# A change to a kernel

A Trainium2 kernel in raw Bass. Each change is traced through the code before it is run; then its result is given, and at the end why.

## The inputs

From the reference program:

~~~python
D_MODEL = 1024
BATCH = 1
SEQ = 256
DEPTH = 1
DEC_BATCH = 1
DEC_SEQ = 64
PAST_LEN = 512
CHUNK = 64
HEAD_DIM = 64
MIX_DIM = D_MODEL
ATT_DIM = MIX_DIM // 2
N_HEADS = ATT_DIM // HEAD_DIM
N_KV_HEADS = max(1, N_HEADS // 4)
Q_PER_KV = N_HEADS // N_KV_HEADS
KV_DIM = N_KV_HEADS * HEAD_DIM
CONV_DIM = MIX_DIM - ATT_DIM
CONV_W = 3
WINDOW = 128
WIN_CHUNKS = WINDOW // CHUNK
IN_DIM = ATT_DIM + 2 * KV_DIM + 3 * CONV_DIM
SPLITS = (ATT_DIM, ATT_DIM + KV_DIM, ATT_DIM + 2 * KV_DIM,
          ATT_DIM + 2 * KV_DIM + CONV_DIM, ATT_DIM + 2 * KV_DIM + 2 * CONV_DIM)
N_EXPERTS = 32
TOP_K = 4
D_FF = D_MODEL
SWIGLU_LIMIT = 7.0
SWIGLU_ALPHA = 1.702
ROW_BLOCK = 128
EPS = 1e-6
NEG = -1e30
kernel_name = 'hybrid_swa_sink_shortconv_moe_stream_step'
_drawn_inputs = setup_inputs
def setup_inputs(seed: int = 0) -> dict:
    key = jax.random.key(seed)
    ks = jax.random.split(key, 19)
    win_cache = min(WINDOW, PAST_LEN)
    def nrm(k, shape, scale=1.0):
        return jax.random.normal(k, shape, jnp.float32) * scale
    return {
        'x_prompt': nrm(ks[0], (BATCH, SEQ, D_MODEL)),
        'x_sample': nrm(ks[1], (DEC_BATCH, DEC_SEQ, D_MODEL)),
        'cache_k': nrm(ks[2], (DEPTH, DEC_BATCH, win_cache, N_KV_HEADS, HEAD_DIM)),
        'cache_v': nrm(ks[3], (DEPTH, DEC_BATCH, win_cache, N_KV_HEADS, HEAD_DIM)),
        'state_conv': nrm(ks[4], (DEPTH, DEC_BATCH, CONV_W - 1, CONV_DIM)),
        'norm1_g': 1.0 + nrm(ks[5], (DEPTH, D_MODEL), 0.1),
        'w_in': nrm(ks[6], (DEPTH, D_MODEL, IN_DIM), D_MODEL ** -0.5),
        'q_norm_g': 1.0 + nrm(ks[7], (DEPTH, HEAD_DIM), 0.1),
        'k_norm_g': 1.0 + nrm(ks[8], (DEPTH, HEAD_DIM), 0.1),
        'sinks': nrm(ks[9], (DEPTH, N_HEADS), 1.0),
        'conv_w': nrm(ks[10], (DEPTH, CONV_W, CONV_DIM), CONV_W ** -0.5),
        'w_out': nrm(ks[11], (DEPTH, MIX_DIM, D_MODEL), MIX_DIM ** -0.5),
        'norm2_g': 1.0 + nrm(ks[12], (DEPTH, D_MODEL), 0.1),
        'w_router': nrm(ks[13], (DEPTH, D_MODEL, N_EXPERTS), D_MODEL ** -0.5),
        'b_router': nrm(ks[14], (DEPTH, N_EXPERTS), 0.01),
        'w_gu': nrm(ks[15], (DEPTH, N_EXPERTS, D_MODEL, 2 * D_FF), D_MODEL ** -0.5),
        'b_gu': nrm(ks[16], (DEPTH, N_EXPERTS, 2 * D_FF), 0.01),
        'w_down': nrm(ks[17], (DEPTH, N_EXPERTS, D_FF, D_MODEL), D_FF ** -0.5),
        'b_down': nrm(ks[18], (DEPTH, N_EXPERTS, D_MODEL), 0.01),
    }
def setup_inputs(seed=0):
    import zlib
    import numpy as np
    out = dict(_drawn_inputs(seed))
    spreads = {}
    factors = {'q_norm_g': 2.719, 'sinks': 8.0, 'b_gu': 8.0, 'b_down': 8.0}
    for name, (base, spread) in spreads.items():
        noise = np.random.default_rng([zlib.crc32(name.encode()), seed]).standard_normal(out[name].shape)
        drawn = base * np.exp(spread * noise) if base else spread * noise
        out[name] = __import__('jax').numpy.asarray(drawn.astype(out[name].dtype))
    for name, factor in factors.items():
        out[name] = (out[name] * factor).astype(out[name].dtype)
    return out
~~~

## The kernel

This version passes the check below. Parts that the changes do not touch are left out, as marked.

~~~python
import itertools
from contextlib import ExitStack
import concourse.bass as bass
from concourse import mybir
ALU = mybir.AluOpType
ACT = mybir.ActivationFunctionType
AX = mybir.AxisListType
F32 = mybir.dt.float32
F32R = mybir.dt.float32r
I32 = mybir.dt.int32
P = 128
CHUNK = 64
HEAD_DIM = 64
# ... lines 14 to 17 left out
CAP = 64
NO_LOGIT = 3.0e38
def hybrid_layer_kernel(nc, x_prompt, x_sample, cache_k, cache_v, state_conv, norm1_g, w_in, q_norm_g,
# ... lines 21 to 23 left out
    SEQ, D = x_prompt.shape[1:]
    DEC = x_sample.shape[1]
# ... lines 26 to 29 left out
    ATT = NH * HEAD_DIM
    CONV = conv_w.shape[2]
    CW = conv_w.shape[1]
    WIN = cache_k.shape[2]
    NE = w_router.shape[2]
    FF = w_down.shape[2]
    KT = D // P
    FT = FF // P
    CT = CONV // P
    TOK = SEQ + DEC
    NT = 3
    TT = [(0, P), (P, P), (2 * P, DEC)]
# ... lines 42 to 45 left out
    MIX = (ATT + CONV) // P
    QKV = ATT + 2 * KV
    PAIRS = NE // 2
# ... lines 49 to 58 left out
    with ctx:
        def sb(name, shape, dt=F32):
            return ctx.enter_context(nc.sbuf_tensor(name, shape, dt))
        class Region:
# ... lines 63 to 67 left out
            def put(self, name, *shape, dt=F32, at=None, rows=P):
                size = 4
                for d in shape:
                    size *= d
                at = self.at if at is None else at
                assert at % 32 == 0 and at + size <= self.size, (self.name, name, at + size)
                self.at = at + -(-size // 32) * 32
                return nc.alloc_sbuf_tensor_at(name, [rows, *shape], dt, offset=self.base + at)
        def sem(name):
            return ctx.enter_context(nc.semaphore(name))
        ps = ctx.enter_context(nc.psum_tensor("ps", [P, 8, 512], F32))
        V_G1, V_CONV, V_QG, V_KG = 0, KT, KT + CW * CT, KT + CW * CT + 1
        V_STATE = V_KG + 1
        V_G2 = V_STATE + (CW - 1) * CT
# ... lines 82 to 96 left out
        work_region = Region("work_region", 39936)
        xT = [work_region.put(f"xT{b}", KT, 2 * CAP) for b in range(2)]
        gu_sb = work_region.put("gu_sb", FLAT)
        b_dn = work_region.put("b_dn", D, rows=NE)
        he = work_region.put("he", FT, 2 * CAP)
        y_hi = work_region.put("y_hi", D, dt=F32R)
        y_lo = work_region.put("y_lo", D, dt=F32R)
        oh = work_region.put("oh", NT, 2, CAP)
        ohg = work_region.put("ohg", NT, 2, CAP)
        ohT = work_region.put("ohT", NT * P, dt=F32R)
        gatesT = work_region.put("gatesT", NT * P, rows=NE)
        ge = work_region.put("ge", FT, 2 * CAP, at=8192)
        ue = work_region.put("ue", FT, 2 * CAP)
        he_last = work_region.put("he_last", FT, 2 * CAP, at=0)
        ohT_last = work_region.put("ohT_last", NT * P, dt=F32R, at=32768)
        v_nat = work_region.put("v_nat", NT, KV, at=0)
        k_out = work_region.put("k_out", 2, KV)
# ... lines 114 to 122 stand in the diff
        probsT = work_region.put("probsT", 2, 512, at=28672)
        qk_sq = work_region.put("qk_sq", 1 + QT, TOK, at=32768)
        junk = work_region.put("junk", D, at=28672)
        hT_short = work_region.put("hT_short", KT, DEC, at=16384)
        hT = work_region.put("hT", KT, P, at=8192)
        junk_h = work_region.put("junk_h", D)
        ident = sb("ident", [P, P])
# ... lines 130 to 135 stand in the diff
        u_last = sb("u_last", [P, 2, CT, CW - 1])
        sink_row = sb("sink_row", [P, NH])
        sink = sb("sink", [P, NH // 2])
        b_rt = sb("b_rt", [P, NE])
        b_guT = sb("b_guT", [P, 2 * FT, NE])
        x = sb("x", [P, NT, D])
        hn = sb("hn", [P, NT, D])
        ckT = sb("ckT", [P, P])
# ... lines 144 to 148 left out
        st = sb("st", [P, 4, NT])
# ... lines 150 to 162 left out
        x_in = [sem(f"x_in{t}") for t in range(2)]
        wqkv_in, wch_in, wb_in, wo_in = sem("wqkv_in"), sem("wch_in"), sem("wb_in"), sem("wo_in")
        first_marked = sem("first_marked")
        b_down_in, sink_in, router_in = sem("b_down_in"), sem("sink_in"), sem("router_in")
        vec_in, bias_in, ck_in, cv_in = (sem(n) for n in ("vec_in", "bias_in", "ck_in", "cv_in"))
        chunk_in = [sem(f"chunk_in{q}") for q in range(RING)]
        chunk_used = sem("chunk_used")
        kv_stored = sem("kv_stored")
        y_stored = sem("y_stored")
        zeroed, consts, eps_set, heads_set = sem("zeroed"), sem("consts"), sem("eps_set"), sem("heads_set")
        router_set, conv_pad = sem("router_set"), sem("conv_pad")
        x_sumsq, x_std, x_rstd, x_scaled = (sem(n) for n in ("x_sumsq", "x_std", "x_rstd", "x_scaled"))
        vec_turned, vec_ready = sem("vec_turned"), sem("vec_ready")
        bias_turned, bias_ready = sem("bias_turned"), sem("bias_ready")
        x_turned, xnT_ready = sem("x_turned"), sem("xnT_ready")
        qk_done, qk_squared, head_ss, head_std, head_rstd, qk_ready = (sem(n) for n in (
            "qk_done", "qk_squared", "head_ss", "head_std", "head_rstd", "qk_ready"))
        v_done, v_ready = sem("v_done"), sem("v_ready")
        u_kept, conv_stored, wo_used = sem("u_kept"), sem("conv_stored"), sem("wo_used")
        bch_done, c_copied, u_ready, cv_step, conv_mixed = (sem(n) for n in (
            "bch_done", "c_copied", "u_ready", "cv_step", "conv_mixed"))
        sink_set, scores_done, smx_step, smx_neg, exp_done, probs_ready = (sem(n) for n in (
            "sink_set", "scores_done", "smx_step", "smx_neg", "exp_done", "probs_ready"))
        probs_turned, probsT_ready, att_done, att_mixed = (sem(n) for n in (
            "probs_turned", "probsT_ready", "att_done", "att_mixed"))
        k_turned, k_out_ready, u_turned, u_out_ready = (sem(n) for n in (
            "k_turned", "k_out_ready", "u_turned", "u_out_ready"))
# ... lines 190 to 195 stand in the diff
        counts_ready = sem("counts_ready")
        rows_moved, round_set = sem("rows_moved"), sem("round_set")
        gates_turned, gatesT_ready = sem("gates_turned"), sem("gatesT_ready")
        oh_ready, ohg_step, ohg_ready, oh_turned, gate_ready, ohT_ready = (sem(n) for n in (
            "oh_ready", "ohg_step", "ohg_ready", "oh_turned", "gate_ready", "ohT_ready"))
        gathered, xT_front, xT_back = sem("gathered"), sem("xT_front"), sem("xT_back")
        hn_padded, x_padded = sem("hn_padded"), sem("x_padded")
        last_in, front_down, front_yh, front_yl, front_added = (sem(n) for n in (
            "last_in", "front_down", "front_yh", "front_yl", "front_added"))
        g_copied, u_copied, gu_turned = sem("g_copied"), sem("u_copied"), sem("gu_turned")
        g_biased, g_ready, u_biased, u_clipped, sig_ready, gs_ready, he_ready = (sem(n) for n in (
            "g_biased", "g_ready", "u_biased", "u_clipped", "sig_ready", "gs_ready", "he_ready"))
        yh_ready, yl_ready = sem("yh_ready"), sem("yl_ready")
        scattered, last_but_one, added, y_ready = (sem(n) for n in ("scattered", "last_but_one", "added", "y_ready"))
# ... lines 210 to 216 left out
        PT = ps[:, 0:2, :]
        AO = ps[:, 2, 0:256]
        KO = ps[:, 2, 256:512].rearrange("p (a n) -> p a n", a=2)
# ... lines 220 to 226 stand in the diff
        TURNED = ps[:, 0:2, :].rearrange("p a (k t) -> p (a k) t", t=P)
        TURNED_SHORT = ps[:, 0, :].rearrange("p (k t) -> p k t", t=DEC)
        TURNED_HALF = [ps[:, bank, :].rearrange("p (k t) -> p k t", t=P) for bank in (1, 0)]
        def gu_banks(j):
            return ps[:, 0:4, :] if j == 0 else ps[:, 4:8, :]
        def by_feature(banks):
            return banks.rearrange("p a n -> p (a n)").rearrange("p (a f c) -> p a f c", a=2, c=2 * CAP)
        def gathered_banks(j):
            first = 4 if j < 2 else 2
            return ps[:, first:first + 2, :].rearrange("p a n -> p (a n)").rearrange("p (k c) -> p k c", c=2 * CAP)
# ... lines 237 to 290 left out
        def _(sp):
# ... lines 292 to 321 left out
            for a, arrived in ((0, chunk_in), (1, None)):
                for n in (ALL - 2, ALL - 1):
                    e, c = ORDER[n]
                    part = slice(a * D, (a + 1) * D)
# ... lines 326 to 329 left out
            sp.dma_start(out_rows[:, :, HALF:D], x[:, 0:2, HALF:D]).then_inc(y_stored, 16)
            sp.wait_ge(added, ADDED_LATE + NT + 3)
            sp.dma_start(y_sample[0][:, HALF:D], x[0:DEC, 2, HALF:D]).then_inc(y_stored, 16)
# ... lines 333 to 344 left out
            sp.wait_ge(kv_stored, 6 * 16)
            sp.wait_ge(conv_stored, 2 * 16)
        @block.gpsimd
        def _(pool):
            pool.memset(ident[:, :], 0.0).then_inc(zeroed, 1)
# ... lines 350 to 355 left out
            pool.iota(row_ids[:, :], pattern=[[1, CAP]], base=1, channel_multiplier=0,
# ... lines 357 to 359 left out
            pool.memset(hn[DEC:P, NT - 1, :], 0.0).then_inc(hn_padded, 1)
# ... lines 361 to 364 left out
            pool.dma_start(rows_of(new_k_sample)[0:roll, :], ck_nat[DEC:WIN, :]).then_inc(kv_stored, 16)
            pool.wait_ge(cv_in, 16)
            pool.dma_start(rows_of(new_v_sample)[0:roll, :], cv_nat[DEC:WIN, :]).then_inc(kv_stored, 16)
# ... lines 368 to 374 stand in the diff
            pool.dma_start(rows_of(new_k_prompt), k_out[:, 0, :]).then_inc(kv_stored, 16)
            pool.dma_start(rows_of(new_k_sample)[roll:WIN, :], k_out[0:DEC, 1, :]).then_inc(kv_stored, 16)
            pool.wait_ge(counts_ready, 2)
            pool.dma_start(b_dn[:, :], b_down[0]).then_inc(b_down_in, 16)
            pool.wait_ge(u_out_ready, 2)
# ... lines 380 to 382 left out
        def _(pe):
            mm = nc.tensor.matmul
            pe.wait_ge(consts, 3)
            for t, (_, n) in enumerate(TT):
# ... lines 387 to 392 left out
                if t == 0:
                    pe.wait_ge(vec_in, 16 * 8)
                    nc.tensor.transpose(ps[:, B_VEC, 0:NV], vec_rows[:, :], ident[0:NV, 0:NV]).then_inc(vec_turned, 1)
                    pe.wait_ge(ck_in, 16)
                    nc.tensor.transpose(ps[:, B_VEC, P:2 * P], ck_nat[:, :], ident[:, :]).then_inc(vec_turned, 1)
# ... lines 398 to 403 left out
            pe.wait_ge(xnT_ready, len(TT) + 2)
# ... lines 405 to 490 left out
            def turn_keys():
                pe.wait_ge(v_ready, 2)
                nc.tensor.transpose(KO[:, 0, :], kT[:, SEQ - WIN:SEQ], ident[:, :])
                nc.tensor.transpose(KO[0:DEC, 1, :], kT[:, SEQ:TOK], ident[:, :]).then_inc(k_turned, 1)
            for n in range(3 * CT):
                j, part = n // 3, n % 3
# ... lines 497 to 524 left out
            def project_out(t, half, tiles=range(MIX)):
                t0, n = TT[t]
                for j in tiles:
                    last = mm(ps[0:n, OUT_BANK[t][half], :], mixT[:, j, t0:t0 + n],
                              w_o[:, j, half * HALF:(half + 1) * HALF], start=(j == 0), stop=(j == MIX - 1))
                    if j == MIX - 1:
                        last.then_inc(out_done, 1)
                    elif t == 1 and half == 1 and j % 2 == 1:
                        last.then_inc(wo_used, 1)
            def project_short():
                t0, n = TT[NT - 1]
                for j in range(MIX):
                    both = [mm(OUT_LAST[half], mixT[:, j, t0:t0 + n], w_o[:, j, half * HALF:(half + 1) * HALF],
                               start=(j == 0), stop=(j == MIX - 1)) for half in range(2)]
                for last in both:
                    last.then_inc(out_done, 1)
            def turn_h(t, out, tiles=range(KT)):
                _, n = TT[t]
# ... lines 543 to 554 stand in the diff
                mm(RK[:, 1, :], ones[:, :], sel[:, 0, :], start=False, stop=True, skip_group_check=True
                   ).then_inc(ranked, 1)
                for t in (0, 2):
                    mm(RK_LAST[:, 0, :], ones[:, :], sel[:, t, :], start=(t == 0), stop=False, skip_group_check=True)
            def ranks_last():
                pe.wait_ge(sel_ready, NT)
                mm(RK_LAST[:, 0, :], before[:, :], sel[:, 1, :], start=False, stop=True, skip_group_check=True
                   ).then_inc(ranked, 1)
                for t in range(NT):
# ... lines 564 to 572 stand in the diff
                                  start=(t == 0 and k % (KT // 2) == 0), stop=(t == tiles[-1]), skip_group_check=True)
                return last
            pe.wait_ge(att_mixed, NCH)
            pe.wait_ge(conv_mixed, CT)
            project_out(0, 0)
            project_out(0, 1)
            project_short()
            pe.wait_ge(h_ready, 2)
# ... lines 581 to 612 stand in the diff
                for s in range(2):
                    for j in range(CT):
                        last = nc.tensor.transpose(ps[0:CW - 1, 6 + s, j * P:(j + 1) * P], u_last[:, s, j, :],
                                                   ident[:, :])
                last.then_inc(u_turned, 1)
            def turn_gates():
                pe.wait_ge(rank_ready, 1)
                for t in range(NT):
                    last = nc.tensor.transpose(GT[:, t * P:(t + 1) * P], gates[:, t, :], ident[:, :])
# ... lines 622 to 648 left out
            def turn_gu(told, banks):
                for part, copied in enumerate((g_copied, u_copied)):
                    pe.wait_ge(copied, told)
# ... lines 652 to 655 left out
            def turn_oh(told):
                pe.wait_ge(ohg_ready, told)
# ... lines 658 to 661 left out
            def scatter(j, u):
                t, half = u // 2, u % 2
                cols = slice(half * HALF, (half + 1) * HALF)
                for y in (y_hi, y_lo):
                    last = mm(ps[:, half, :], ohT[:, t * P:(t + 1) * P], y[:, cols],
                              start=(y is y_hi), stop=(y is y_lo and j != BIASED), skip_group_check=True)
                if j == BIASED:
                    last = mm(ps[:, half, :], gatesT[:, t * P:(t + 1) * P], b_dn[:, cols], start=False, stop=True,
                              skip_group_check=True)
                last.then_inc(scattered, 1)
            def keep_left():
                pe.wait_ge(added, 2 * NT * (PAIRS - 2))
                pe.wait_ge(u_biased, PAIRS)
                pe.wait_ge(x_padded, 1)
                for t in range(NT):
                    mm(ps[:, LAST_BANK[2 * t], :], ident[:, :], x[:, t, 0:HALF], start=True, stop=False,
                       skip_group_check=True)
            for j in range(PAIRS):
                pe.wait_ge(xT_front, j + 1)
                if j >= 2:
                    pe.wait_ge(u_biased, j)
                for k in range(GUC):
                    if k == (KT // 2 if j == 0 else 0):
                        pe.wait_ge(xT_back, j + 1)
                    gate_up(j, k)
                    if k == 3 and j == 0:
# ... lines 688 to 693 stand in the diff
                    if k in (1, 3, 5) and j >= 2:
                        if k == 1:
                            pe.wait_ge(ohT_ready, j - 1)
# ... lines 697 to 704 left out
                    if k in (3, 5) and j + 1 < PAIRS:
# ... lines 706 to 709 left out
                        gather(j + 1, (k - 3) // 2).then_inc(gathered, 1)
                if j == 0:
                    continue
                pe.wait_ge(he_ready, j)
                if j + 1 < PAIRS:
                    pe.wait_ge(xT_front, j + 2)
                    pe.wait_ge(xT_back, j + 2)
# ... lines 717 to 754 left out
            pe.wait_ge(he_ready, PAIRS)
# ... lines 756 to 775 left out
            def again(n, e):
                pe.wait_ge(added, n * 2 * NT + ADDED_LATE)
                pe.wait_ge(oh_ready, n + PAIRS)
                for half in range(2):
                    gather(PAIRS, half, experts=1).then_inc(gathered, 1)
                turn_oh(n + PAIRS)
                pe.wait_ge(xT_front, n + PAIRS)
                pe.wait_ge(xT_back, n + PAIRS)
# ... lines 784 to 791 left out
                pe.wait_ge(he_ready, n + PAIRS)
# ... lines 793 to 813 left out
        def _(act):
            A = nc.scalar.activation
            rows = vec_rows
            act.dma_start(rows[V_G1:V_G1 + KT, :], norm1_g.rearrange("l (k p) -> (l k) p", p=P)).then_inc(vec_in, 16)
# ... lines 818 to 825 left out
            act.dma_start(rows[V_G2:NV, :], norm2_g.rearrange("l (k p) -> (l k) p", p=P)).then_inc(vec_in, 16)
            act.dma_start(ck_nat[:, :], cache_k[0, 0].rearrange("t h d -> t (h d)")).then_inc(ck_in, 16)
            act.dma_start(cv_nat[:, :], cache_v[0, 0].rearrange("t h d -> t (h d)")).then_inc(cv_in, 16)
            act.dma_start(sink_row[:, :], sinks.to_broadcast([P, NH])).then_inc(sink_in, 16)
            act.wait_ge(eps_set, 1)
            for t, (_, n) in enumerate(TT):
# ... lines 832 to 834 left out
                A(junk[0:n, :], x[0:n, t, :], ACT.Square, accum_out=st[0:n, 0, t:t + 1]).then_inc(x_sumsq, 1)
# ... lines 836 to 838 left out
            def square_head(i):
                act.wait_ge(qk_done, i + 1)
                A(qk_sq[:, i, :], ps[:, QK_BANK[i], 0:TOK], ACT.Square).then_inc(qk_squared, 1)
# ... lines 842 to 845 left out
            for i in range(1 + QT):
                square_head(i)
                if i == 0:
                    act.wait_ge(bias_turned, 1)
                    nc.scalar.copy(b_guT[:, :, :].rearrange("p f e -> p (f e)"), ps[:, 6, :]).then_inc(bias_ready, 1)
# ... lines 851 to 853 left out
            nc.scalar.copy(v_nat[:, 0:2, :].rearrange("p t n -> p (t n)"), ps[:, V_BANK, 0:2 * P]).then_inc(v_ready, 1)
            nc.scalar.copy(v_nat[0:DEC, 2, :], ps[0:DEC, V_BANK, 2 * P:3 * P]).then_inc(v_ready, 1)
            root_head(QT)
            def exps(c):
                off, n = key_window(c)
                act.wait_ge(smx_neg, 2 * (c + 1))
                for b in range(4):
                    A(probs[:, b, off:off + n], SC[:, b, off:off + n], ACT.Exp, bias=smx[:, 2, b:b + 1],
                      scale=HEAD_DIM ** -0.5, accum_out=smx[:, 4, b:b + 1]).then_inc(exp_done, 1)
                A(smx[:, 5, :], smx[:, 3, :], ACT.Exp).then_inc(exp_done, 1)
# ... lines 864 to 873 left out
            for n in range(3 * CT):
                if n % 3 == 0:
# ... lines 876 to 878 left out
                    nc.scalar.copy(c_sb[:, :], ps[:, BCH_BANK[0], 0:TOK]).then_inc(c_copied, 1)
# ... lines 880 to 884 left out
                elif n == 1:
                    act.wait_ge(k_turned, 1)
                    nc.scalar.copy(k_out[:, 0, :], KO[:, 0, :]).then_inc(k_out_ready, 1)
                    nc.scalar.copy(k_out[0:DEC, 1, :], KO[0:DEC, 1, :]).then_inc(k_out_ready, 1)
            act.wait_ge(u_ready, CT)
            for s, at in enumerate((SEQ, UW - (CW - 1))):
                nc.scalar.copy(u_last[:, s, :, :], uT[:, :, at:at + CW - 1]).then_inc(u_kept, 1)
            def square_h(t):
                _, n = TT[t]
                nth = NTH_TILE.index(t)
                act.wait_ge(h_ready, 2 * (nth + 1))
                if nth:
                    act.wait_ge(h_sumsq, nth)
                A(junk_h[0:n, :], x[0:n, t, :], ACT.Square, accum_out=st[0:n, 0, t:t + 1]).then_inc(h_sumsq, 1)
            def root_h(t):
                _, n = TT[t]
# ... lines 901 to 927 stand in the diff
                act.wait_ge(g_ready, told)
                A(xT[j % 2][:, :, :], ge[:, :, :], ACT.Sigmoid, scale=ALPHA).then_inc(sig_ready, 1)
            def scale_y(told, rows):
# ... lines 931 to 938 stand in the diff
                    act.wait_ge(gates_turned, 1)
                    nc.scalar.copy(gatesT[:, :], GT).then_inc(gatesT_ready, 1)
                    act.wait_ge(u_turned, 1)
                    for s in range(2):
                        nc.scalar.copy(u_out[:, s, :], ps[0:CW - 1, 6 + s, :]).then_inc(u_out_ready, 1)
                if j >= 1:
                    sigmoid(j, j - 1)
                if j >= 2:
# ... lines 947 to 956 stand in the diff
                copy_g(gu_banks(j))
            sigmoid(PAIRS, PAIRS - 1)
            act.wait_ge(chunk_used, used_up_to(NE - 3, CH - 1))
# ... lines 960 to 964 left out
            A(y_hi[:, 0:HALF], Y_LAST[:, 0, :], ACT.Copy, scale=gate_row[:, 0:1]).then_inc(front_yh, 1)
            act.wait_ge(chunk_used, ALL)
            A(y_hi[:, HALF:D], Y_LAST[:, 1, :], ACT.Copy, scale=gate_row[:, 0:1]).then_inc(yh_ready, 1)
            for t, (_, n) in enumerate(TT):
                act.wait_ge(scattered, 2 * NT * (PAIRS - 2) + t + 1)
                nc.scalar.copy(x[0:n, t, 0:HALF], ps[0:n, LAST_BANK[2 * t], :]).then_inc(front_added, 1)
            act.wait_ge(front_added, 2)
            act.dma_start(y_prompt[0].rearrange("(t p) d -> p t d", p=P)[:, :, 0:HALF], x[:, 0:2, 0:HALF]
                          ).then_inc(y_stored, 16)
            act.wait_ge(front_added, 3)
# ... lines 975 to 981 stand in the diff
                act.wait_ge(chunk_used, n * CH + ALL)
                scale_y(n + PAIRS, Y)
            further_rounds(act, again)
        @block.vector
        def _(dve):
# ... lines 987 to 989 left out
            V.memset(head_ones[:, :], 0.0).then_inc(heads_set, 1)
            dve.wait_ge(heads_set, 1)
# ... lines 992 to 997 stand in the diff
            V.memset(uT[:, :, 0:CW - 1], 0.0).then_inc(conv_pad, 1)
            for t, (_, n) in enumerate(TT):
                dve.wait_ge(x_std, t + 1)
                V.reciprocal(st[0:n, 2, t:t + 1], st[0:n, 1, t:t + 1]).then_inc(x_rstd, 1)
                dve.wait_ge(x_rstd, t + 1)
                V.tensor_scalar(hn[0:n, t, :], x[0:n, t, :], st[0:n, 2, t:t + 1], None, ALU.mult
                                ).then_inc(x_scaled, 1)
            dve.wait_ge(vec_turned, 2)
            V.tensor_copy(vec[:, :], ps[:, B_VEC, 0:NV]).then_inc(vec_ready, 1)
            V.tensor_copy(ckT[:, :], ps[:, B_VEC, P:2 * P]).then_inc(vec_ready, 1)
            dve.wait_ge(vec_ready, 1)
            for t, (t0, n) in enumerate(TT):
# ... lines 1010 to 1016 left out
            V.tensor_copy(uT[:, :, SEQ + CW - 1:SEQ + 2 * (CW - 1)],
                          vec[:, V_STATE:V_G2].rearrange("p (r c) -> p c r", r=CW - 1)).then_inc(conv_pad, 1)
            for i in range(1 + QT):
# ... lines 1020 to 1022 left out
                if i == 0:
                    V.scalar_tensor_tensor(out=kT[:, :], in0=ps[:, QK_BANK[i], 0:TOK], scalar=vec[:, V_KG:V_KG + 1],
                                           in1=qk_sq[:, i, :], op0=ALU.mult, op1=ALU.mult).then_inc(qk_ready, 1)
# ... lines 1026 to 1040 left out
            def softmax(c):
# ... lines 1042 to 1048 left out
                V.scalar_tensor_tensor(out=smx[:, 1, :], in0=smx[:, 0, :], scalar=HEAD_DIM ** -0.5, in1=sink[:, :],
                                       op0=ALU.mult, op1=ALU.max).then_inc(smx_step, 1)
                dve.wait_ge(smx_step, S + 2)
                V.tensor_scalar(smx[:, 2, :], smx[:, 1, :], -1.0, None, ALU.mult).then_inc(smx_neg, 1)
# ... lines 1053 to 1058 left out
                V.tensor_tensor(probs[:, :, off:off + n], probs[:, :, off:off + n],
                                smx[:, 7, :].unsqueeze(2).to_broadcast([P, 4, n]), ALU.mult).then_inc(probs_ready, 1)
            def convolve(j):
# ... lines 1062 to 1076 left out
                V.tensor_scalar(cv[:, :], uT[:, j, 0:W], tap(0), None, ALU.mult).then_inc(cv_step, 1)
                dve.wait_ge(cv_step, 3 * j + 2)
                V.scalar_tensor_tensor(out=cv[:, :], in0=uT[:, j, 1:1 + W], scalar=tap(1), in1=cv[:, :],
                                       op0=ALU.mult, op1=ALU.add).then_inc(cv_step, 1)
                dve.wait_ge(cv_step, 3 * j + 3)
                V.scalar_tensor_tensor(out=cv[:, :], in0=uT[:, j, 2:2 + W], scalar=tap(2), in1=cv[:, :],
                                       op0=ALU.mult, op1=ALU.add).then_inc(rows_moved, 1)
# ... lines 1084 to 1102 left out
            def add_h(t, half):
                _, n = TT[t]
                cols = slice(half * HALF, (half + 1) * HALF)
                dve.wait_ge(out_done, (1, 5, 4)[t] + (half if t < 2 else 0))
                out = ps[0:n, OUT_BANK[t][half], :] if t < 2 else OUT_LAST[half]
                V.tensor_tensor(x[0:n, t, cols], out, x[0:n, t, cols], ALU.add).then_inc(h_ready, 1)
            def invert_h(t):
# ... lines 1110 to 1120 stand in the diff
                ins.then_inc(route, 1)
                dve.wait_ge(route, n_route[0])
            def choose(t):
                _, n = TT[t]
                nth = NTH_TILE.index(t)
                dve.wait_ge(logits_done, nth + 1)
                dve.wait_ge(h_rstd, nth + 1)
                then(V.scalar_tensor_tensor(out=lg[0:n, t, :], in0=LG[t][0:n, :], scalar=st[0:n, 2, t:t + 1],
                                            in1=b_rt[0:n, :], op0=ALU.mult, op1=ALU.add))
# ... lines 1130 to 1133 left out
                V.tensor_scalar(neg_top[0:n, t:t + 1], top8[0:n, t, 0:1], -1.0, None, ALU.mult).then_inc(top_ready, 1)
                dve.wait_ge(sel_ready, nth + 1)
            def rank_tiles(tiles, src, told):
                dve.wait_ge(ranked, told)
                then(V.scalar_tensor_tensor(out=rank[:, tiles, :], in0=src, scalar=1.0, in1=sel[:, tiles, :],
                                            op0=ALU.add, op1=ALU.mult))
                n = len(range(NT)[tiles])
                return V.tensor_tensor(oh[:, tiles, :, :],
# ... lines 1142 to 1148 stand in the diff
            add_h(0, 1)
# ... lines 1150 to 1167 stand in the diff
                then(V.tensor_reduce(gsum[:, :], gates[:, :, :], AX.X, ALU.add))
                then(V.memset(gsum[DEC:P, 2:3], 1.0))
                then(V.reciprocal(gsum[:, :], gsum[:, :]))
                then(V.tensor_tensor(gates[:, :, :], gates[:, :, :],
                                     gsum[:, :].unsqueeze(2).to_broadcast([P, NT, NE]), ALU.mult))
# ... lines 1173 to 1178 left out
            def mark(e, experts=2):
                return V.tensor_tensor(
                    oh[:, :, 0:experts, :],
                    row_ids[:, :].unsqueeze(1).unsqueeze(1).to_broadcast([P, NT, experts, CAP]),
                    rank[:, :, bass.ds(e, experts)].unsqueeze(3).to_broadcast([P, NT, experts, CAP]), ALU.is_equal)
            def mark_gates(told, e, experts=2):
                V.tensor_tensor(
                    ohg[:, :, 0:experts, :],
                    row_ids[:, :].unsqueeze(1).unsqueeze(1).to_broadcast([P, NT, experts, CAP]),
                    rank[:, :, bass.ds(e, experts)].unsqueeze(3).to_broadcast([P, NT, experts, CAP]), ALU.is_equal
                    ).then_inc(ohg_step, 1)
                dve.wait_ge(ohg_step, told)
                V.tensor_tensor(ohg[:, :, 0:experts, :], ohg[:, :, 0:experts, :],
                                gates[:, :, bass.ds(e, experts)].unsqueeze(3).to_broadcast([P, NT, experts, CAP]),
                                ALU.mult).then_inc(ohg_ready, 1)
            def split_ohT(told, to):
# ... lines 1195 to 1203 stand in the diff
                each = 2 * CAP // experts
                def biased(part, to):
                    to_e = to[:, :, :].rearrange("p f (s c) -> p f s c", c=each)
                    bias = b_guT[:, part * FT:(part + 1) * FT, bass.ds(e, experts)].unsqueeze(3)
                    return V.tensor_tensor(to_e,
                                           by_feature(banks)[:, part, :, :].rearrange("p f (s c) -> p f s c", c=each),
                                           bias.to_broadcast([P, FT, experts, each]), ALU.add)
                dve.wait_ge(gu_turned, 2 * told - 1)
                biased(0, ge).then_inc(g_biased, 1)
                dve.wait_ge(g_biased, told)
                V.tensor_scalar(ge[:, :, :], ge[:, :, :], LIMIT, None, ALU.min).then_inc(g_ready, 1)
                dve.wait_ge(gu_turned, 2 * told)
                biased(1, ue).then_inc(u_biased, 1)
                dve.wait_ge(u_biased, told)
                V.tensor_scalar(ue[:, :, :], ue[:, :, :], LIMIT, -LIMIT, ALU.min, ALU.max).then_inc(u_clipped, 1)
            def hidden(told, j, to=he):
                sg = xT[j % 2]
                dve.wait_ge(sig_ready, told)
                V.tensor_tensor(sg[:, :, :], ge[:, :, :], sg[:, :, :], ALU.mult).then_inc(gs_ready, 1)
                dve.wait_ge(u_clipped, told)
                dve.wait_ge(gs_ready, told)
                V.scalar_tensor_tensor(out=to[:, :, :], in0=ue[:, :, :], scalar=1.0, in1=sg[:, :, :],
                                       op0=ALU.add, op1=ALU.mult).then_inc(he_ready, 1)
            def split_yl(told, rows):
                dve.wait_ge(yh_ready, told)
                V.scalar_tensor_tensor(out=y_lo[:, :], in0=rows.rearrange("p a n -> p (a n)"),
                                       scalar=gate_row[:, 0:1], in1=y_hi[:, :],
                                       op0=ALU.mult, op1=ALU.subtract).then_inc(yl_ready, 1)
            def add_rows(base, u, bank):
                t, half = u // 2, u % 2
                _, m = TT[t]
                cols = slice(half * HALF, (half + 1) * HALF)
# ... lines 1236 to 1242 stand in the diff
                    mark(2 * j + 2).then_inc(oh_ready, 1)
                if j == 0:
                    finish_routing()
# ... lines 1246 to 1251 left out
                        dve.wait_ge(chunk_used, used_up_to(2 * j - 3, CH - 1))
                    hidden(j, j - 1)
                if j >= 2:
# ... lines 1255 to 1266 stand in the diff
                    mark_gates(j, 2 * j - 2)
                dve.wait_ge(chunk_used, used_up_to(2 * j + 1, GUC - 1))
                if j >= 1:
                    dve.wait_ge(he_ready, j)
# ... lines 1271 to 1288 left out
            for half in range(2):
                dve.wait_ge((front_yh, yh_ready)[half], (1, PAIRS)[half])
                cols = slice(half * HALF, (half + 1) * HALF)
                V.scalar_tensor_tensor(out=y_lo[:, cols], in0=Y_LAST[:, half, :], scalar=gate_row[:, 0:1],
                                       in1=y_hi[:, cols], op0=ALU.mult, op1=ALU.subtract
                                       ).then_inc((front_yl, yl_ready)[half], 1)
            for t, (_, n) in enumerate(TT):
                dve.wait_ge(scattered, 2 * NT * (PAIRS - 2) + NT + t + 1)
                V.tensor_tensor(x[0:n, t, HALF:D], ps[0:n, LAST_BANK[2 * t + 1], :], x[0:n, t, HALF:D], ALU.add
                                ).then_inc(added, 1)
            def next_round(q):
                V.tensor_scalar(row_ids[:, :], row_ids[:, :], float(CAP), None, ALU.add).then_inc(round_set, 1)
                dve.wait_ge(round_set, q)
                V.memset(smx[:, 0, 2:3], 0.0)
            def again(n, e):
                dve.wait_ge(added, n * 2 * NT + ADDED_LATE)
# ... lines 1305 to 1311 stand in the diff
                gate_and_up(n + PAIRS, gu_banks(PAIRS), e, 1)
                hidden(n + PAIRS, PAIRS)
                dve.wait_ge(gate_ready, n + PAIRS)
# ... lines 1315 to 1319 left out
_INS = ['x_prompt', 'x_sample', 'cache_k', 'cache_v', 'state_conv', 'norm1_g', 'w_in', 'q_norm_g', 'k_norm_g',
        'sinks', 'conv_w', 'w_out', 'norm2_g', 'w_router', 'b_router', 'w_gu', 'b_gu', 'w_down', 'b_down']
# ... lines 1322 to 1340 left out
~~~

## The check

Each version is built for the chip and then run in the instruction-level simulator with its race detector on. The run must end, and the outputs must be finite and agree with the reference within bounds. A version can fail by a data race, a semaphore race, a deadlock, NaN or inf, wrong values, a read of memory that it has not written, or a refusal by the build. The simulator fills memory that was never written with NaN and refuses most reads of bytes that still belong to an earlier tile. The race detector takes semaphore waits and drains, with what follows from them, as order. Queue order serves between TensorE's matmuls and transposes, except in the row-tile case below; on another engine it does not order a compute instruction's write after an earlier compute instruction's read, whatever the distance. It also counts as data races, when nothing orders them, two engines on one PSUM bank and 32-partition quadrant, reads included; two matmuls from different row tiles of one tiling mode into one bank and quadrant; and two Pool instructions in which different Q7 cores both read or both write the same 16 partitions, the cores being counted from each operand's start partition. A wait on an engine's compute instruction covers its earlier compute instructions. Most reads of SBUF or PSUM bytes last written under another tensor's name are refused, padding included.

## Change 1, to the kernel above

~~~diff
--- before.py
+++ after.py
@@ -114,9 +114,9 @@
         ck_nat = work_region.put("ck_nat", KV)
         cv_nat = work_region.put("cv_nat", KV)
         vec_rows = work_region.put("vec_rows", P, rows=NV)
-        g2 = work_region.put("g2", D, at=4096)
         xnT = work_region.put("xnT", KT, TOK, at=8192)
         w_rt = work_region.put("w_rt", KT, NE)
+        lg_parts = work_region.put("lg_parts", P)
         qT = work_region.put("qT", NCH, NH // NKV, CHUNK, at=20480)
         kT = work_region.put("kT", TOK)
         c_sb = work_region.put("c_sb", TOK)
@@ -130,6 +130,7 @@
         ones = sb("ones", [P, P])
         before = sb("before", [P, P])
         head_ones = sb("head_ones", [P, P])
+        fold = sb("fold", [P, NE])
         row_ids = sb("row_ids", [P, CAP])
         eps = sb("eps", [P, 1])
         vec = sb("vec", [P, NV])
@@ -190,6 +191,7 @@
         out_done, h_ready, h_sumsq, h_std, h_rstd, hn_ready = (sem(n) for n in (
             "out_done", "h_ready", "h_sumsq", "h_std", "h_rstd", "hn_ready"))
         h_turned, hT_ready, logits_done = sem("h_turned"), sem("hT_ready"), sem("logits_done")
+        fold_set, parts_done, parts_copied = sem("fold_set"), sem("parts_done"), sem("parts_copied")
         router_scaled, counted = sem("router_scaled"), sem("counted")
         route, top_ready, gexp_done, sel_ready, ranked, rank_ready = (sem(n) for n in (
             "route", "top_ready", "gexp_done", "sel_ready", "ranked", "rank_ready"))
@@ -220,7 +222,8 @@
         OUT_BANK = [(3, 4), (5, 6)]
         OUT_LAST = [ps[0:DEC, 7, :], ps[DEC:2 * DEC, 2, :]]
         NTH_TILE = (0, 2, 1)
-        LG = [ps[:, bank, 0:NE] for bank in (3, 5, 4)]
+        LG_PARTS = [ps[:, bank, 0:P] for bank in (3, 6, 4)]
+        LG = [ps[:, bank, P:P + NE] for bank in (3, 6, 4)]
         RK = ps[:, 7, 0:2 * NE].rearrange("p (t e) -> p t e", t=2)
         RK_LAST = ps[:, 2, 0:NE].unsqueeze(1)
         COUNTS = ps[:, 7, 2 * NE:3 * NE]
@@ -368,7 +371,6 @@
             pool.wait_ge(v_ready, 2)
             pool.dma_start(w_rt[:, :, :], w_router.rearrange("l (k p) e -> p (l k) e", p=P)).then_inc(router_in, 16)
             pool.dma_start(b_rt[:, :], b_router.to_broadcast([P, NE])).then_inc(router_in, 16)
-            pool.dma_start(g2[:, :], norm2_g.to_broadcast([P, D])).then_inc(router_in, 16)
             pool.dma_start(rows_of(new_v_prompt), v_nat[:, 1, :]).then_inc(kv_stored, 16)
             pool.dma_start(rows_of(new_v_sample)[roll:WIN, :], v_nat[0:DEC, 2, :]).then_inc(kv_stored, 16)
             pool.wait_ge(k_out_ready, 2)
@@ -543,12 +545,18 @@
                 for i, k in enumerate(tiles):
                     last = nc.tensor.transpose(out[:, i, :], x[0:n, t, k * P:(k + 1) * P], ident[0:n, 0:n])
                 last.then_inc(h_turned, 1)
+            def logit_parts(t):
+                _, n = TT[t]
+                for k in range(KT):
+                    q = k % 4
+                    last = mm(LG_PARTS[t][q * NE:(q + 1) * NE, 0:n], w_rt[:, k, :],
+                              (hT_short if t == NT - 1 else hT)[:, k, 0:n], start=(k < 4), stop=(k >= 4))
+                    if k >= 4:
+                        last.then_inc(parts_done, 1)
             def logits(t):
                 _, n = TT[t]
-                for k in range(KT):
-                    last = mm(LG[t][0:n, :], (hT_short if t == NT - 1 else hT)[:, k, 0:n], w_rt[:, k, :],
-                              start=(k == 0), stop=(k == KT - 1))
-                last.then_inc(logits_done, 1)
+                pe.wait_ge(parts_copied, NTH_TILE.index(t) + 1)
+                mm(LG[t][0:n, :], lg_parts[:, 0:n], fold[:, :], start=True, stop=True).then_inc(logits_done, 1)
             def ranks_first():
                 pe.wait_ge(sel_ready, 2)
                 mm(RK[:, :, :], before[:, :], sel[:, 0:NT:2, :], start=True, stop=False, skip_group_check=True)
@@ -564,9 +572,9 @@
                     last = mm(COUNTS, ones[:, :], sel[:, t, :], start=(t == 0), stop=(t == NT - 1),
                               skip_group_check=True)
                 last.then_inc(counted, 1)
-            def gather(j, half, tiles=range(NT), experts=2):
+            def gather(j, half, tiles=range(NT), experts=2, some=slice(None)):
                 out = gathered_banks(j)
-                for k in range(half * KT // 2, (half + 1) * KT // 2):
+                for k in range(half * KT // 2, (half + 1) * KT // 2)[some]:
                     for t in tiles:
                         last = mm(out[:, k, 0:experts * CAP], hn[:, t, k * P:(k + 1) * P],
                                   oh[:, t, 0:experts, :].rearrange("p s c -> p (s c)"),
@@ -581,32 +589,40 @@
             turn_h(0, TURNED)
             project_out(1, 0, range(MIX // 2))
             pe.wait_ge(router_scaled, 1)
+            pe.wait_ge(fold_set, 4)
             pe.wait_ge(hT_ready, 1)
+            logit_parts(0)
+            project_out(1, 0, range(MIX // 2, MIX - 2))
             logits(0)
-            project_out(1, 0, range(MIX // 2, MIX))
+            project_out(1, 0, range(MIX - 2, MIX))
             pe.wait_ge(h_ready, 4)
             turn_h(2, TURNED_SHORT)
-            project_out(1, 1, range(MIX // 2))
+            project_out(1, 1, range(2))
             pe.wait_ge(hT_ready, 2)
+            logit_parts(2)
+            project_out(1, 1, range(2, MIX // 2))
             logits(2)
             pe.wait_ge(h_ready, 5)
             turn_h(1, TURNED_HALF[0], range(KT // 2))
-            project_out(1, 1, range(MIX // 2, MIX))
+            project_out(1, 1, range(MIX // 2, MIX - 1))
             ranks_first()
-            pe.wait_ge(h_ready, 6)
-            turn_h(1, TURNED_HALF[1], range(KT // 2, KT))
-            pe.wait_ge(hT_ready, 4)
-            logits(1)
+            project_out(1, 1, range(MIX - 1, MIX))
             pe.wait_ge(first_marked, 1)
             pe.wait_ge(hn_padded, 1)
             pe.wait_ge(hn_ready, 2)
-            gather(0, 0, (0, 2))
+            gather(0, 0, (0, 2), some=slice(0, 2))
+            pe.wait_ge(h_ready, 6)
+            turn_h(1, TURNED_HALF[1], range(KT // 2, KT))
+            gather(0, 0, (0, 2), some=slice(2, 4))
+            pe.wait_ge(hT_ready, 4)
+            logit_parts(1)
+            gather(0, 1, (0, 2), some=slice(0, 2))
+            logits(1)
+            gather(0, 1, (0, 2), some=slice(2, 4))
             ranks_last()
-            gather(0, 1, (0, 2))
             pe.wait_ge(oh_ready, 1)
             pe.wait_ge(hn_ready, NT)
-            for half in range(2):
-                gather(0, half, (1,)).then_inc(gathered, 1)
+            gather(0, 0, (1,)).then_inc(gathered, 1)
             def turn_u():
                 pe.wait_ge(u_kept, 2)
                 pe.wait_ge(gatesT_ready, 1)
@@ -688,6 +704,7 @@
                         turn_u()
                     if k == 1:
                         if j == 0:
+                            gather(0, 1, (1,)).then_inc(gathered, 1)
                             turn_gates()
                         if j == 1:
                             turn_gu(1, gu_banks(0))
@@ -901,27 +918,39 @@
                 act.wait_ge(h_sumsq, NTH_TILE.index(t) + 1)
                 A(st[0:n, 1, t:t + 1], st[0:n, 0, t:t + 1], ACT.Sqrt, bias=eps[0:n, :], scale=1.0 / D
                   ).then_inc(h_std, 1)
+            def scale_h(t):
+                _, n = TT[t]
+                act.wait_ge(h_rstd, NTH_TILE.index(t) + 1)
+                A(hn[0:n, t, :], x[0:n, t, :], ACT.Copy, scale=st[0:n, 2, t:t + 1]).then_inc(hn_ready, 1)
+            def copy_parts(t):
+                _, n = TT[t]
+                nth = NTH_TILE.index(t)
+                act.wait_ge(parts_done, 4 * (nth + 1))
+                if nth:
+                    act.wait_ge(logits_done, nth)
+                nc.scalar.copy(lg_parts[:, 0:n], LG_PARTS[t][:, 0:n]).then_inc(parts_copied, 1)
             square_h(0)
             act.wait_ge(h_turned, 1)
             nc.scalar.copy(hT[:, :, :], TURNED).then_inc(hT_ready, 1)
             root_h(0)
+            scale_h(0)
+            copy_parts(0)
             square_h(2)
             root_h(2)
             act.wait_ge(h_turned, 2)
             nc.scalar.copy(hT_short[:, :, :], TURNED_SHORT).then_inc(hT_ready, 1)
-            act.wait_ge(logits_done, 1)
-            for half in range(2):
-                act.wait_ge(h_turned, 3 + half)
-                nc.scalar.copy(hT[:, half * KT // 2:(half + 1) * KT // 2, :], TURNED_HALF[half]).then_inc(hT_ready, 1)
+            scale_h(2)
+            copy_parts(2)
+            act.wait_ge(h_turned, 3)
+            nc.scalar.copy(hT[:, 0:KT // 2, :], TURNED_HALF[0]).then_inc(hT_ready, 1)
             square_h(1)
+            copy_parts(1)
             root_h(1)
+            scale_h(1)
             def exp_gates():
                 act.wait_ge(top_ready, NT)
                 for t, (_, n) in enumerate(TT):
                     A(gates[0:n, t, :], lg[0:n, t, :], ACT.Exp, bias=neg_top[0:n, t:t + 1]).then_inc(gexp_done, 1)
-            def copy_xT(told, j):
-                act.wait_ge(gathered, 2 * told - 1)
-                nc.scalar.copy(xT[j % 2][:, 0:KT // 2, :], gathered_banks(j)[:, 0:KT // 2, :]).then_inc(xT_front, 1)
             def copy_g(banks):
                 nc.scalar.copy(gu_sb[:, 0:FF], banks[:, 0:2, :].rearrange("p a n -> p (a n)")).then_inc(g_copied, 1)
             def sigmoid(told, j):
@@ -931,8 +960,6 @@
                 act.wait_ge(gate_ready, told)
                 A(y_hi[:, :], rows.rearrange("p a n -> p (a n)"), ACT.Copy, scale=gate_row[:, 0:1]
                   ).then_inc(yh_ready, 1)
-            act.wait_ge(kv_stored, 6 * 16)
-            copy_xT(1, 0)
             exp_gates()
             for j in range(PAIRS):
                 if j == 0:
@@ -947,10 +974,6 @@
                     act.wait_ge(chunk_used, used_up_to(2 * j - 3, CH - 1))
                     act.wait_ge(scattered, 2 * NT * (j - 2))
                     scale_y(j - 1, Y)
-                if j + 1 < PAIRS:
-                    if j >= 1:
-                        act.wait_ge(he_ready, j)
-                    copy_xT(j + 2, j + 1)
                 act.wait_ge(chunk_used, used_up_to(2 * j + 1, GUC - 1))
                 if j >= 1:
                     act.wait_ge(he_ready, j)
@@ -975,7 +998,6 @@
             act.dma_start(y_sample[0][:, 0:HALF], x[0:DEC, 2, 0:HALF]).then_inc(y_stored, 16)
             def again(n, e):
                 act.wait_ge(scattered, n * 2 * NT + 2 * NT * (PAIRS - 2))
-                copy_xT(n + PAIRS, PAIRS)
                 act.wait_ge(chunk_used, n * CH + ALL - DNC)
                 copy_g(gu_banks(PAIRS))
                 sigmoid(n + PAIRS, PAIRS)
@@ -992,6 +1014,9 @@
             for g in range(2):
                 half = slice(g * HEAD_DIM, (g + 1) * HEAD_DIM)
                 V.memset(head_ones[half, half], 1.0).then_inc(heads_set, 1)
+            for q in range(P // NE):
+                part = slice(q * NE, (q + 1) * NE)
+                V.tensor_copy(fold[part, :], ident[part, part]).then_inc(fold_set, 1)
             V.memset(gates[DEC:P, NT - 1, :], 0.0).then_inc(router_set, 1)
             V.memset(sel[DEC:P, NT - 1, :], 0.0).then_inc(router_set, 1)
             V.memset(top4[:, :, :], NO_LOGIT).then_inc(router_set, 1)
@@ -1110,11 +1135,6 @@
                 _, n = TT[t]
                 dve.wait_ge(h_std, NTH_TILE.index(t) + 1)
                 V.reciprocal(st[0:n, 2, t:t + 1], st[0:n, 1, t:t + 1]).then_inc(h_rstd, 1)
-            def norm_h(t):
-                _, n = TT[t]
-                dve.wait_ge(h_rstd, NTH_TILE.index(t) + 1)
-                V.scalar_tensor_tensor(out=hn[0:n, t, :], in0=x[0:n, t, :], scalar=st[0:n, 2, t:t + 1],
-                                       in1=g2[0:n, :], op0=ALU.mult, op1=ALU.mult).then_inc(hn_ready, 1)
             n_route = [0]
             def then(ins):
                 n_route[0] += 1
@@ -1142,7 +1162,7 @@
                                        row_ids[:, :].unsqueeze(1).unsqueeze(1).to_broadcast([P, n, 2, CAP]),
                                        rank[:, tiles, 0:2].unsqueeze(3).to_broadcast([P, n, 2, CAP]), ALU.is_equal)
             dve.wait_ge(router_set, 3)
-            dve.wait_ge(router_in, 48)
+            dve.wait_ge(router_in, 32)
             V.tensor_tensor(w_rt[:, :, :], w_rt[:, :, :],
                             vec[:, V_G2:NV].unsqueeze(2).to_broadcast([P, KT, NE]), ALU.mult).then_inc(router_scaled, 1)
             add_h(0, 0)
@@ -1150,18 +1170,17 @@
             add_h(2, 0)
             add_h(2, 1)
             invert_h(0)
-            norm_h(0)
             choose(0)
             add_h(1, 0)
             invert_h(2)
-            norm_h(2)
             choose(2)
+            rank_tiles(slice(0, NT, 2), RK[:, :, :], 1).then_inc(first_marked, 1)
             add_h(1, 1)
-            rank_tiles(slice(0, NT, 2), RK[:, :, :], 1).then_inc(first_marked, 1)
+            dve.wait_ge(h_turned, 4)
+            V.tensor_copy(hT[:, KT // 2:KT, :], TURNED_HALF[1]).then_inc(hT_ready, 1)
             invert_h(1)
             choose(1)
             rank_tiles(slice(1, 2), RK_LAST[:, :, :], 2).then_inc(oh_ready, 1)
-            norm_h(1)
             def finish_routing():
                 dve.wait_ge(gexp_done, NT)
                 then(V.tensor_tensor(gates[:, :, :], gates[:, :, :], sel[:, :, :], ALU.mult))
@@ -1195,9 +1214,13 @@
                 dve.wait_ge(oh_turned, told)
                 V.tensor_reduce(gate_row[:, :], OT[:, 0:NT * P], AX.X, ALU.add).then_inc(gate_ready, 1)
                 V.tensor_scalar(to[:, :], OT[:, 0:NT * P], 0.0, None, ALU.is_gt).then_inc(ohT_ready, 1)
-            def copy_xT(told, j):
-                dve.wait_ge(gathered, 2 * told)
-                V.tensor_copy(xT[j % 2][:, KT // 2:KT, :], gathered_banks(j)[:, KT // 2:KT, :]).then_inc(xT_back, 1)
+            def copy_xT(told, j, half):
+                tiles = slice(half * KT // 2, (half + 1) * KT // 2)
+                gain = vec[:, V_G2 + half * KT // 2:V_G2 + (half + 1) * KT // 2].unsqueeze(2)
+                dve.wait_ge(gathered, 2 * told - 1 + half)
+                V.tensor_tensor(xT[j % 2][:, tiles, :], gathered_banks(j)[:, tiles, :],
+                                gain.to_broadcast([P, KT // 2, 2 * CAP]), ALU.mult
+                                ).then_inc((xT_front, xT_back)[half], 1)
             def copy_u(banks):
                 V.tensor_copy(gu_sb[:, FF:FLAT], banks[:, 2:4, :].rearrange("p a n -> p (a n)")).then_inc(u_copied, 1)
             def gate_and_up(told, banks, e, experts=2):
@@ -1236,7 +1259,8 @@
                 dve.wait_ge(scattered, base + u + 1)
                 V.tensor_tensor(x[0:m, t, cols], ps[0:m, bank, :], x[0:m, t, cols], ALU.add).then_inc(added, 1)
             dve.wait_ge(kv_stored, 6 * 16)
-            copy_xT(1, 0)
+            copy_xT(1, 0, 0)
+            copy_xT(1, 0, 1)
             for j in range(PAIRS):
                 if j + 1 < PAIRS:
                     dve.wait_ge(gathered, 2 * (j + 1))
@@ -1255,12 +1279,13 @@
                     dve.wait_ge(gate_ready, j - 1)
                     dve.wait_ge(scattered, 2 * NT * (j - 2))
                     split_yl(j - 1, Y)
-                    for u in range(2 * NT):
+                for u in range(2 * NT):
+                    if j >= 2:
                         add_rows(2 * NT * (j - 2), u, u % 2)
-                if j + 1 < PAIRS:
-                    if j >= 1:
-                        dve.wait_ge(he_ready, j)
-                    copy_xT(j + 2, j + 1)
+                    if u in (3, 5) and j + 1 < PAIRS:
+                        if j >= 1:
+                            dve.wait_ge(he_ready, j)
+                        copy_xT(j + 2, j + 1, (u - 3) // 2)
                 if j >= 1:
                     if j >= 2:
                         dve.wait_ge(oh_turned, j - 1)
@@ -1305,7 +1330,8 @@
                 dve.wait_ge(oh_turned, n + PAIRS - 1)
                 mark(e, 1).then_inc(oh_ready, 1)
                 mark_gates(n + PAIRS, e, 1)
-                copy_xT(n + PAIRS, PAIRS)
+                for half in range(2):
+                    copy_xT(n + PAIRS, PAIRS, half)
                 split_ohT(n + PAIRS, ohT)
                 dve.wait_ge(chunk_used, n * CH + ALL - DNC)
                 copy_u(gu_banks(PAIRS))
~~~

### Trace

1. Inventory, in diff order.
 - `g2` goes; `lg_parts` [P,128] follows `w_rt` in work_region.
 - `fold` [P,32] and semaphores `fold_set`, `parts_done`, `parts_copied` are new.
 - `LG` moves to columns 128:160 of banks 3, 6, 4; `LG_PARTS` takes columns 0:128.
 - The Pool load of g2 goes; `router_in` is awaited at 32.
 - PE: `logit_parts`, folding `logits`, `gather(..., some=)`, new interleaving; the last gather moves into the pair loop at k=1.
 - ACT: `scale_h`, `copy_parts`; `copy_xT` goes with its waits on kv_stored and he_ready.
 - DVE: fold copies, second-half `hT` copy, both `copy_xT` halves with the norm2 gain, placed at u=3 and u=5; `norm_h` goes.

2. Space. `xnT` covers 8192 to 18432 (8*320*4), `w_rt` ends at 19456, `lg_parts` at 19968, and `qT` starts at 20480. Later `b_dn` (16384 to 20480) covers lg_parts. Its DMA waits `counts_ready` 2; the counts need sel of all three tiles, hence `logits(1)`, the last reader. No clash.

3. Do four column groups in one bank destroy each other's sums? For k=0..3, start=True writes partitions 0:32, 32:64, 64:96, 96:128; k=4..7 add to them. The Trainium skill's PSUM page gives the cleared zone as bank × written quadrants, so each start clears only its own. `parts_done` rises by 4 per tile, matching 4, 8, 12. The fold matmul starts in the same bank at columns 128:160 and clears bits, not data, after `parts_copied`. Arithmetic: fold[32q+i, i]=1 sums the four partials. Correct.

4. Bank occupancy. Bank 3 is free after h_ready 2. Bank 4, for tile 2, is likewise free. Bank 6 held project_out(1,1), read by add_h(1,1); PE waits h_ready 6 before logit_parts(1). Gather 0 uses banks 4 and 5. Bank 4 has been left by ACT (parts_copied 2) and DVE (sel_ready 2); bank 5 by add_h(1,0), h_ready 5. While ACT reads bank 6, PE writes bank 5. Nothing collides.

5. Split projections and gathers. MIX=8: tile 1 half 0 runs 0..3, 4..5, 6..7; half 1 runs 0..1, 2..3, 4..6, 7. Every j appears once and `wo_used` still rises at 1, 3, 5. Gather bank 4 starts at k=0, bank 5 at k=4, only for t=0; the later k find cleared bits and overwrite. Tile 1 is added last. Sums stay whole.

6. `hT_ready` now has two incrementers. ACT gives 1, 2, 3; DVE gives one after `h_turned` 4. Can DVE satisfy PE's wait at 2? PE issues the fourth turn after that wait, so no; the wait at 4 needs all of them. Reuse of hT: PE's turn_h(1) instructions follow logit_parts(0), whose completion h_turned 3 and 4 cover. lg_parts reuse waits logits_done 1, then 2. These close.

7. Cycle test. ACT scale_h(2) needs DVE invert_h(2), behind add_h(1,0), needing out_done 5; PE reaches that after logits(0), which needs only copy_parts(0). DVE ranks tiles 0 and 2 after `ranks_first`; PE then finishes projection 7 and waits first_marked. add_h(1,1) gets out_done 6, PE turns the second half, DVE copies it, logit_parts(1) runs, ACT copies. No cycle.

8. hn. ACT writes tiles 0, 2, 1, each after its h_rstd; PE waits hn_ready 2, then 3. Rows 64:128 of tile 2 come from the Pool memset, with hn_padded awaited. The gain moves to xT: `vec[:, V_G2+4*half ...]` indexes feature tile k, partition p, matching gathered rows. Values agree. The operand is one PSUM and one SBUF input, legal for DVE.

9. Pair loop. j=0: gathered 1 allows the front copy and k=0; at k=1 gathered becomes 2, the back copy runs, and k=4 waits xT_back 1. Gather 1 at k=3 and k=5 overwrites bank 4 after xT_front 1 and bank 5 after xT_back 1. A middle trip, j=8: DVE adds u=0..3, then copies at gathered 19, adds 4 and 5, then copies at 20; PE's gather half 0 stands at k=3, ahead of k=5. The scatter calls themselves are left out; nothing printed makes a cycle. At j=15 the copy is skipped. xT[(j+1)%2] was last read by DVE's hidden product (he_ready j) and by PE before gathered. v_nat and k_out under xT[0] remain guarded by DVE's kv_stored 96. In `again`, the two halves follow gathered.

10. fold's source. `V.tensor_copy(fold[part, :], ident[part, part])` runs on DVE right after the head_ones memsets. `ident` is written by Pool: `pool.memset(ident[:, :], 0.0).then_inc(zeroed, 1)`, then completed in left-out lines signalled through `consts`, which PE awaits at 3. Which wait orders DVE after Pool? Printed DVE lines before the copies hold only `dve.wait_ge(heads_set, 1)`, raised by DVE itself. The hunk between that loop and `V.memset(gates...)` is fully printed and has no wait. Three lines ahead of the head_ones memset are left out; no printed memset there needs Pool's data. `fold_set` 4 orders PE behind DVE, not DVE behind Pool. The first waits that could carry Pool's order to DVE, such as vec_turned 2 (PE having passed consts 3), come later. The Trainium skill's overview says that engines run in parallel and meet only through semaphores, so this is an unordered write and read of ident across two engines, unless a left-out line waits.

11. Consequence. DVE reaches the copies after a few small instructions, while Pool is still making ident. The read may see zero bytes, and the detector would then report the missing order itself.

12. Weighing. Banks, gathers, counts and aliases all close. The remaining exposure is ident read by DVE with no printed wait on `consts`; it stands at the very start, ahead of anything else. The forecast is a data race, with doubt because three lines at the head of the DVE block are not printed.

Verdict before the run: it fails with a data race (chance of passing: 36 in 100).

### Result

The version failed with a data race.

~~~text
PsumBankConflict: PSUM bank conflict (core 0): PE WRITE(ps) and the earlier Activation READ(ps) both use PSUM bank 6, partitions 0-31, and nothing orders them: the earlier instruction is Activation instruction #91 and engine PE is only synchronized with Activation instructions through #90.
Prior Instruction I-4939 : ACT TensorCopy wait:S[u_turned]>=1 out=[dt.float32@probsT_83_set:[[1024, 2], [1, 512]]] in=[dt.float32@ps_set+3072:[[4096, 2], [1, 512]]]  update:S[u_out_ready]++1
Current Instruction I-1669 :  PE Matmult out=[dt.float32@ps_set+3072:[[4096, 64], [1, 512]]] in=[dt.float32@ring_49_set+33792:[[34816, 128], [1, 512]], dt.float32@xT1_58_set:[[1024, 128], [1, 64]]] start_tensor_calc=True stop_tensor_calc=False tile_size=(128, 64) tile_position=(0, 0) 
~~~

## Trying a fix

The message says that PE writes bank 6, from element 3072, reading `xT1`, while ACT instruction #91, the `u_out` copy that waits `u_turned` 1, may still read it; PE is ordered only through ACT #90. The write is pair 1's `gate_up` into `gu_banks(1)`, banks 4 to 7. `turn_u` puts the `u_last` transposes in banks 6 and 7 during pair 0. Before the change ACT copied `u_out` and then ran `copy_xT(2, 1)`, so PE's wait for `xT_front` 2 covered both reads. The change gives `xT_front` to DVE, which waits for neither. Step 9 followed the data of `xT`, but not this order. A repair has to put both copies, `u_out_ready` 2, ahead of pair 1's writes. In `again`, `xT_front` likewise carried ACT's reads of `LAST_BANK`; `front_added` 3 carries that order too. That those banks overlap `gu_banks(PAIRS)` is likely, resting on a left-out line.

~~~diff
--- before.py
+++ after.py
@@ -695,4 +695,6 @@
             for j in range(PAIRS):
                 pe.wait_ge(xT_front, j + 1)
+                if j == 1:
+                    pe.wait_ge(u_out_ready, 2)
                 if j >= 2:
                     pe.wait_ge(u_biased, j)
@@ -797,4 +799,5 @@
                     gather(PAIRS, half, experts=1).then_inc(gathered, 1)
                 turn_oh(n + PAIRS)
+                pe.wait_ge(front_added, 3)
                 pe.wait_ge(xT_front, n + PAIRS)
                 pe.wait_ge(xT_back, n + PAIRS)
~~~

`u_out_ready` reaches 2 once both copies are done, and those need only `gatesT_ready` and `u_turned` from pair 0, so PE's new wait closes no cycle. `front_added` reaches 3 before ACT enters its further rounds. ACT's later PSUM reads remain covered by `g_copied` and, likely, by `yh_ready` in left-out scatter lines. The main risk is another order that ACT's `xT_front` used to carry, or a later fault in the re-timed pair loop. Chance of passing: 77 in 100.

The patched version passed the check.

The run confirms the patched version on the check; it was not run on a chip. Waiting for `u_out_ready` 2 cures the fault and keeps the change; pair 1's first matmul gives up any overlap with those copies. "those need only `gatesT_ready` and `u_turned`" is false: ACT also waits for `gates_turned` 1 and, ahead of it, `top_ready`. The `front_added` hunk guesses at the left-out `LAST_BANK` and no run tested it alone.

## Why change 1 failed

The deciding rule is one PSUM bank and quadrant for two engines that nothing orders; it stands in the check's text and in the Trainium skill's PSUM page. Before the change, ACT's place in its own program protected these lines: its increment of `xT_front` came after the `u_out` copies. That page says a collision raises an error on the chip and spoils reads. Nothing guarantees the distance, so a chip is exposed; whether the two would meet there was not run.

The trace in hindsight. The forecast was right, by a wrong cause. Step 10 decided it, from unprinted lines at the head of the DVE block: it named DVE's read of `ident`. The patched version keeps that read and those copies unchanged and passes, so the doubt is settled for the checker; a left-out line likely orders them. Step 11 falls with it: DVE does not reach the copies "while Pool is still making ident". Step 12's "remaining exposure" was none.

Step 12 is false where it says "Banks, gathers, counts and aliases all close". Bank 6 was open at pair 1, and by the printed lines bank 7 likewise for s=1.

Step 1 listed ACT's `copy_xT` as gone "with its waits on kv_stored and he_ready", but no later step followed its lost `xT_front` increment. Step 9 tested xT slots and gather banks 4 and 5, not banks 6 and 7 at j=1.

To carry over. When an increment such as `xT_front` moves to another engine, list the earlier instructions of the old engine that waiters on it also covered. For each read or write among them, find another order before the waiting engine's next conflicting access: in SBUF one to the same bytes of which at least one is a write, in PSUM any access to the same bank and quadrant.
